# A change to a kernel

A Trainium2 kernel in raw Bass. Each change is traced through the code before it is run; then its result is given, and at the end why.

## The inputs

From the reference program:

~~~python
D_MODEL = 1024
BATCH = 1
SEQ = 1024
DEPTH = 1
CHUNK = 64
D_MIX = D_MODEL
D_MLSTM = D_MIX // 2
D_POOL = D_MIX - D_MLSTM
N_MLSTM_HEADS = 4
HEAD_DIM = D_MLSTM // N_MLSTM_HEADS
POOL_WINDOWS = (2, 4, 8, 16)
N_POOL_GROUPS = len(POOL_WINDOWS)
POOL_GROUP_DIM = D_POOL // N_POOL_GROUPS
CONV_WIDTH = 4
D_FF = 4 * D_MODEL
OFF_Q = 0
OFF_K = OFF_Q + D_MLSTM
OFF_V = OFF_K + D_MLSTM
OFF_G = OFF_V + D_MLSTM
OFF_O = OFF_G + 2 * N_MLSTM_HEADS
OFF_P = OFF_O + D_MLSTM
D_IN = OFF_P + D_POOL
ALPHA = (2.0 * DEPTH) ** 0.25
BETA = (8.0 * DEPTH) ** -0.25
LN_EPS = 1e-5
_first_inputs = first_inputs
_narrow_inputs = first_inputs
N_META = 16
Q_BLOCK = 128
D_CONV = 512
CONV_WIDTH_2 = 31
N_HEADS = 8
QK_NOPE = 64
QK_ROPE = 32
V_HEAD = 64
D_ATTN = N_HEADS * V_HEAD
Q_LORA = 384
KV_LORA = 256
ROPE_THETA = 10000.0
D_MIX_2 = D_CONV + D_ATTN
D_IN_2 = 2 * D_CONV + Q_LORA + KV_LORA + QK_ROPE
D_FF_2 = 2816
FFN_CONV_WIDTH = 3
EPS = 1e-6
NEG = -1e30
D_MIX_3 = 2 * D_MODEL
def setup_inputs(seed=0):
    out = dict(first_inputs(seed))
    for name, value in second_inputs(seed + 1).items():
        if name != "x":
            out[name + "_2"] = value
    for name, value in third_inputs(seed + 2).items():
        if name != "x":
            out[name + "_3"] = value
    return out
def setup_inputs(seed=0):
    import zlib
    import numpy as np
    out = dict(_drawn_inputs(seed))
    spreads = {}
    factors = {}
    for name, (base, spread) in spreads.items():
        noise = np.random.default_rng([zlib.crc32(name.encode()), seed]).standard_normal(out[name].shape)
        drawn = base * np.exp(spread * noise) if base else spread * noise
        out[name] = __import__('jax').numpy.asarray(drawn.astype(out[name].dtype))
    for name, factor in factors.items():
        out[name] = (out[name] * factor).astype(out[name].dtype)
    return out
~~~

## The kernel

This version passes the check below. Parts that the changes do not touch are left out, as marked.

~~~python
from contextlib import ExitStack
import numpy as np
import concourse.bass as bass
from concourse import mybir
P = 128
S = 1024
D = 1024
DC = D // P
META = 16
WIDE = 1044
F32, F32R = mybir.dt.float32, mybir.dt.float32r
ACT, ALU, AX = mybir.ActivationFunctionType, mybir.AluOpType, mybir.AxisListType
ALPHA = 2.0 ** 0.25
LN_EPS, EPS = 1e-5, 1e-6
BLOCKS = 8
TWO = [(0, 512), (512, 512)]
THREE = [(0, 348), (348, 348), (696, 348)]
FFN2 = [(14, 342), (356, 342), (698, 342)]
H1, FF1 = 4, 32
OFF_G, OFF_O, OFF_P = 1536, 1544, 2056
CONV1 = 4
H2, QK, NOPE, ROPE = 8, 96, 64, 32
CONV2, FF2, CONV3 = 31, 22, 3
# ... lines 24 to 30 stand in the diff
N_TILES = -(-N_BLOCKS // BLOCKS)
VECTORS = [
# ... lines 33 to 47 left out
        self.key, self.first, self.width, self.cols = key, first, width, cols
        self.slot, self.freed, self.done, self.tiles = slot, (slot, freed), None, 0
class Lane:
    def __init__(self, e, own):
        self.e, self.own, self.tail, self.seen = e, own, None, {}
    def wait_ge(self, stream, value):
        if self.seen.get(stream.name, 0) < value:
            self.seen[stream.name] = value
            self.e.wait_ge(stream.sem, stream.base + value)
    def settle(self):
        if self.tail is not None:
            self.wait_ge(*self.tail)
    def mark(self, ins, inc):
# ... lines 61 to 64 left out
        stream = inc or self.own
# ... lines 66 to 68 left out
    def tt(self, out, a, b, op, inc=None):
        self.mark(self.e.tensor_tensor(out, a, b, op), inc)
    def ts(self, out, a, s1, s2, op0, op1, inc=None):
        if s2 is None:
            self.mark(self.e.tensor_scalar(out, a, s1, None, op0), inc)
        else:
            self.mark(self.e.tensor_scalar(out, a, s1, s2, op0, op1), inc)
    def stt(self, out, a, s, b, op0, op1, inc=None):
        self.mark(self.e.scalar_tensor_tensor(out, a, s, b, op0, op1), inc)
    def scan(self, out, a, b, first, op0, op1, inc=None):
        self.mark(self.e.tensor_tensor_scan(out, a, b, first, op0, op1), inc)
    def reduce(self, out, a, op, inc=None, negate=False):
        self.mark(self.e.tensor_reduce(out, a, AX.X, op, negate=negate), inc)
    def reciprocal(self, out, a, inc=None):
        self.mark(self.e.reciprocal(out, a), inc)
    def dcopy(self, out, a, inc=None):
        self.mark(self.e.tensor_copy(out, a), inc)
    def memset(self, out, value, inc=None):
        self.mark(self.e.memset(out, value), inc)
    def act(self, out, a, func, bias=0.0, scale=1.0, accum=None, inc=None):
        if accum is None:
            self.mark(self.e.activation(out, a, func, bias=bias, scale=scale), inc)
        else:
            self.mark(self.e.activation(out, a, func, bias=bias, scale=scale, accum_out=accum), inc)
    def copy(self, out, a, inc=None):
        self.mark(self.e.copy(out, a), inc)
    def mm(self, products, inc, transpose=False):
        for out, lhsT, rhs, start, stop in products:
            if transpose:
                ins = self.e.transpose(out, lhsT, rhs)
            else:
                ins = self.e.matmul(out, lhsT, rhs, start=start, stop=stop, skip_group_check=True)
        self.mark(ins, inc)
# ... lines 102 to 104 left out
def advance(steps, n):
    for _ in range(n):
        if next(steps, None) is None:
            return
def drain(steps):
    for _ in steps:
        pass
def block_of(name, k, cols):
    return (name, k * P, P, [(0, cols, P)] if isinstance(cols, int) else cols)
def halves_of(t):
    return t.rearrange("p (a b) -> p a b", a=2)
def thirds_of(t):
    return t.rearrange("p (a b) -> p a b", a=3)
class Core:
# ... lines 119 to 122 left out
        self.w_hi = [sb(f"w_hi{i}", [P, BLOCKS, P], F32R) for i in range(3)]
        self.w_lo = [sb(f"w_lo{i}", [P, BLOCKS, P], F32R) for i in range(3)]
        self.w_landed = [self.s(f"w_landed{i}") for i in range(3)]
        self.w_rounded, self.w_ready = self.s("w_rounded"), self.s("w_ready")
# ... lines 127 to 129 left out
        self.blocks, self.tile_used, self.tiles_done = [], [], 0
        self.products, self.finished, self.at = {}, [], {}
        self.cast_next, self.load_next = 0, 0
        self.x_plain = self.same_place("x_plain", [P, 2, DC, WIDE])
        self.x_hi = sb("x_hi", [P, DC, WIDE], F32R)
        self.x_lo = sb("x_lo", [P, DC, WIDE], F32R)
# ... lines 136 to 139 left out
        self.ones = sb("ones", [P, P])
        self.head_row = sb("head_row", [H1, H1, P])
        self.tiny = sb("tiny", [P, 4])
        self.ps = ctx.enter_context(nc.psum_tensor("psum", [P, 8, 512], F32))
        self.const, self.ones_set = self.s("constants_landed"), self.s("ones_set")
        self.hi = lambda k: self.x_hi[:, k, :]
        self.lo = lambda k: self.x_lo[:, k, :]
    def s(self, name):
        if name not in self.streams:
            self.streams[name] = Stream(self.ctx.enter_context(self.nc.semaphore(name)), name)
        return self.streams[name]
# ... lines 151 to 159 left out
    def column(self, name, i):
        c = VCOL[name] + i
        return self.vec[:, c:c + 1]
    def real(self, m):
        return self.res[:, m, META:META + S]
    def claim(self, key, width, cols, parts=1):
        before = []
        if width != self.kind:
            before = [(s, n) for s, n in zip(self.slots, self.slot_uses)]
            self.kind, self.turn = width, 0
        at = self.turn % (4 if width == 1 else 2)
        self.turn += 1
        before.append((self.slots[at], self.slot_uses[at]))
        self.slot_uses[at] += parts
        p = Product(key, at * width, width, cols, self.slots[at], self.slot_uses[at])
        assert key not in self.products, key
        self.products[key] = p
        return p, before
    def view(self, p, rows=slice(0, P)):
        return self.ps[rows, p.first:p.first + p.width, 0:p.cols]
    def product(self, t, key, chunks, hi, lo, pieces, ready, parts=1):
        p, before = self.claim(key, len(pieces), pieces[0][1], parts)
        block0 = len(self.blocks)
        self.blocks += chunks
        for stream, value in before:
            t.wait_ge(stream, value)
        for i, (t0, m) in enumerate(pieces):
# ... lines 187 to 211 left out
        before = []
# ... lines 213 to 218 left out
        assert key not in self.products, key
        self.products[key] = p
        return p, before
    def three(self, t, out, w, x, first, last):
        whi, wlo = w
        xhi, xlo = x
        t.e.matmul(out, whi, xhi, start=first, stop=False, skip_group_check=True)
        t.e.matmul(out, whi, xlo, start=False, stop=False, skip_group_check=True)
        return t.e.matmul(out, wlo, xhi, start=False, stop=last, skip_group_check=True)
    def close(self, t, ins, p, used):
        if used or p:
            t.mark(ins, self.pe_products)
        if used:
            self.tile_used.append((self.pe_products, self.pe_products.count))
            self.tiles_done += 1
        if p:
            p.tiles, p.done = self.tiles_done, (self.pe_products, self.pe_products.count)
            self.finished.append(p)
# ... lines 237 to 239 left out
        for i, (t0, m) in enumerate(pieces):
# ... lines 241 to 253 left out
    def moving_product(self, t, key, chunks, hi, lo, starts, ready):
        tile, at = divmod(len(self.blocks), BLOCKS)
        assert at == 0 and len(chunks) == BLOCKS
        self.blocks += chunks
        w_hi, w_lo = [w[tile % 3][:, :, :].rearrange("p a b -> p (a b)") for w in (self.w_hi, self.w_lo)]
        t.wait_ge(self.w_ready, 4 * tile + 4)
        for n, t0 in enumerate(starts):
# ... lines 261 to 263 left out
            for k in range(len(hi)):
# ... lines 265 to 270 left out
                ins = t.e.matmul(out, x_lo, w_hi[:, cols], start=False, stop=last_k, skip_group_check=True)
                self.close(t, ins, p if last_k else None, last_k and n == len(starts) - 1)
                yield True
    def label(self, name):
        self.at[name] = (self.tiles_done, len(self.finished))
# ... lines 276 to 295 left out
    def load(self, d, tiles_done):
        while self.load_next < min(tiles_done + 6, N_TILES):
            n = self.load_next
            if n >= 3:
                d.wait_ge(self.w_ready, 4 * (n - 2))
            d.dma(self.w_raw[n % 3][:, :, :], self.dram["w"][n], self.w_landed[n % 3])
            self.load_next += 1
    def root_guess(self, a, out, sums, n, eps, inc):
        a.act(out, sums, ACT.Ln, bias=self.tiny[:, 0:1] if eps == LN_EPS else self.tiny[:, 1:2], scale=1.0 / n)
        a.settle()
        a.act(out, out, ACT.Exp, scale=-0.5, inc=inc)
    def root_newton(self, v, out, scratch, sums, n, eps, inc=None, sums_taken=None):
# ... lines 308 to 313 left out
        v.tt(out, out, scratch, ALU.mult, inc=inc)
# ... lines 315 to 317 left out
class HalfNorm:
# ... lines 319 to 321 left out
        self.total, self.summed, self.mean = s("norm_total"), s("norm_summed"), s("norm_mean")
        self.centred, self.square, self.squares_summed = s("norm_centred"), s("norm_square"), s("norm_squares_summed")
        self.guess, self.scaled = s("norm_guess"), s("norm_scaled")
    def pe_sum(self, t, u, total):
        i = u % 2
        t.wait_ge(self.total, u + 1)
        t.wait_ge(self.k.ones_set, 1)
        t.mm([(self.k.ps[:, 4 + i, :], self.k.ones[:, :], total, True, True)], self.summed)
    def pe_square(self, t, u, k, square):
        t.wait_ge(self.square, 8 * u + k + 1)
        t.mm([(self.k.ps[:, 6 + u % 2, :], self.k.ones[:, :], square, k == 0, k == 7)], self.squares_summed)
    def act_mean(self, a, u, mean):
        a.wait_ge(self.summed, u + 1)
        a.act(mean, self.k.ps[:, 4 + u % 2, :], ACT.Copy, scale=1.0 / D, inc=self.mean)
    def act_square(self, a, u, k, x, squares):
        n = len(squares)
        a.wait_ge(self.centred, 8 * u + k + 1)
        a.wait_ge(self.squares_summed, 8 * u + max(k - n + 1, 0))
        a.act(squares[k % n], x, ACT.Square, inc=self.square)
    def dve_centre(self, v, u, k, x, mean):
        v.wait_ge(self.mean, u + 1)
        v.tt(x, x, mean, ALU.subtract, inc=self.centred)
    def act_guess(self, a, u, root, eps):
        a.wait_ge(self.squares_summed, 8 * u + 8)
        self.k.root_guess(a, root, self.k.ps[:, 6 + u % 2, :], D, eps, self.guess)
    def dve_root(self, v, u, root, tmp, eps):
        v.wait_ge(self.guess, u + 1)
# ... lines 349 to 354 stand in the diff
                 for j in range(4 * half + 4)]
    ORDER = [0, 1, 2, 4, 5, 6, 7, 3]
# ... lines 357 to 422 left out
        k, ps = self.k, self.k.ps
        advance(fill, self.FILL[0])
        k.label(("attend", h))
        for r, row in enumerate((self.row_m, self.row_am)):
# ... lines 427 to 449 left out
        for i, (half, j, t0, w) in enumerate(self.BLOCKS_OF):
# ... lines 451 to 476 left out
        k, ps = self.k, self.k.ps
# ... lines 478 to 533 left out
        k, ps = self.k, self.k.ps
# ... lines 535 to 559 left out
        sums = ps[:, 6:8, :]
# ... lines 561 to 578 left out
        a.act(e_row, e_row, ACT.Exp, scale=-1.0)
        a.settle()
        a.wait_ge(k.ones_set, 1)
        a.act(e_row, e_row, ACT.Ln, bias=k.tiny[0:4, 2:3], inc=self.softplus)
# ... lines 583 to 647 left out
    def dve_attend(self, v, h):
        k, ps = self.k, self.k.ps
# ... lines 650 to 659 left out
        for i, (half, j, t0, w) in enumerate(self.BLOCKS_OF):
# ... lines 661 to 669 left out
            total = self.hbuf[:, t0:half * 512 + 512]
# ... lines 671 to 690 left out
    def dve(self, v):
        k, ps, work = self.k, self.k.ps, self.work
# ... lines 693 to 703 left out
        B, M, AM = self.row_b[0:4, 0:S], self.row_m[0:4, 0:S], self.row_am[0:4, 0:S]
# ... lines 705 to 721 left out
        v.tt(B, i_row, A, ALU.subtract, inc=self.rows)
        v.settle()
        v.scan(M, one_row, B, 0.0, ALU.mult, ALU.max, inc=self.rows)
        v.settle()
        v.tt(AM, A, M, ALU.add, inc=self.rows)
# ... lines 727 to 735 left out
        for i, c in enumerate(self.ORDER):
# ... lines 737 to 739 left out
            else:
                g = c - 4
                v.stt(halves_of(k.x_lo[:, c, 0:S]), ps[:, 4 + 2 * (g % 2):6 + 2 * (g % 2), :], k.column("pool_scale", g),
# ... lines 743 to 749 stand in the diff
        self.kept = ExitStack()
        self.total2 = core.sbuf("squares_2", [P, WIDE], ctx=self.kept)
        with ExitStack() as ctx:
            with ExitStack() as inner:
                self.h_hi = core.sbuf("h1_hi", [P, 6, S], F32R, ctx=inner)
                self.h_lo = core.sbuf("h1_lo", [P, 6, S], F32R, ctx=inner)
                self.tmp = core.sbuf("h1_tmp", [P, 2, S], ctx=inner)
                self.total = core.sbuf("total_1", [P, S], ctx=inner)
# ... lines 758 to 765 stand in the diff
        self.events = [(j, 0) for j in range(4)] + [(j, 1) for j in range(4)] + [(j, None) for j in range(4, FF1)]
# ... lines 767 to 773 stand in the diff
        d.wait_ge(self.mixer.m_ready, 8)
        for i in range(4):
            d.dma(k.res[:, 2 * i:2 * i + 2, META:META + S], dram["x"][2 * i:2 * i + 2].rearrange("k p t -> p k t"), self.x_again[i])
        k.load(d, k.at["norm 2"][0])
# ... lines 778 to 784 stand in the diff
            d.dma(dram["spill_2"][:, :, c0:c1], k.res[:, :, c0:c1], self.h0_spilled)
    def h_done(self, j):
        return self.event[(j, 1) if j < 4 else (j, None)] + 1
    def pe_out_first(self, t):
        k, m_ready, products = self.k, self.mixer.m_ready, []
        for m in range(3):
# ... lines 791 to 793 left out
            p, before = k.claim(("out1", 0, m), 1, 512)
            for stream, value in before:
                t.wait_ge(stream, value)
            products.append((p, tile))
        for n, c in enumerate(self.ORDER):
            t.wait_ge(m_ready, n + 1)
            for p, tile in products:
                t.wait_ge(k.w_ready, 4 * tile + n // 2 + 1)
                w = k.w_hi[tile % 3][:, n, :], k.w_lo[tile % 3][:, n, :]
                ins = k.three(t, k.ps[:, p.first, :], w, (k.x_hi[:, c, 0:512], k.x_lo[:, c, 0:512]), n == 0, n == 7)
                if n == 7:
                    k.close(t, ins, p, True)
    def pe_out(self, t, i, first=0):
# ... lines 807 to 810 left out
                                      TWO[i:i + 1], lambda c, _: [(m_ready, c + 1)])
    def pe_hidden(self, t, j, half):
# ... lines 813 to 820 stand in the diff
                                      TWO if half is None else TWO[half:half + 1], lambda c, i: [(self.h_ready, self.h_done(ks[c]))])
    def pe_norm(self, t, u, squares, fill, n, name):
# ... lines 823 to 835 left out
    def pe(self, t):
# ... lines 837 to 841 left out
        fill = self.pe_out(t, 1)
# ... lines 843 to 848 left out
        fill = rows(0)
        self.pe_norm(t, 1, self.squares, fill, self.NORM1[1], "1")
        drain(fill)
        k.label(("apply 1", 1))
        drain(rows(1))
        k.label(("group", 0))
        for g in range(FF1 // 4 - 1):
            for j in range(4 * g + (4 if g == 0 else 2), 4 * g + 6):
                drain(self.pe_hidden(t, j, None))
            drain(self.pe_project(t, g))
            k.label(("group", g + 1))
        for j in range(FF1 - 2, FF1):
            drain(self.pe_hidden(t, j, None))
# ... lines 862 to 872 stand in the diff
            if p.key[0] != "ff1":
# ... lines 874 to 880 left out
            a.wait_ge(*p.done)
            a.wait_ge(self.h_ready, e - 1)
# ... lines 883 to 889 stand in the diff
        i, cols = u % 2, slice(512 * (u % 2), 512 * (u % 2) + 512)
        self.norm.act_mean(a, u, mean)
        self.act_products(a, ("sum " + name, i))
        self.act_products(a, ("mean " + name, i))
        for c in range(8):
            self.norm.act_square(a, u, c, self.k.real(c)[:, cols], squares)
            self.act_products(a, ("square " + name, i, c))
        self.norm.act_guess(a, u, root, eps)
        for c in range(8):
            a.wait_ge(self.norm.scaled, 8 * u + c + 1)
            apply(c, cols, self.k.real(c)[:, cols])
            self.act_products(a, ("apply " + name, i, c))
    def act(self, a):
        k = self.k
        self.act_at = [len(k.finished[:k.at["mixed"][1]])]
        def apply_1(c, cols, x):
            a.act(x, x, ACT.Identity, bias=k.column("ln1_b", c))
            a.settle()
            a.wait_ge(*k.products["out1", cols.start // 512, 7].done)
# ... lines 909 to 913 left out
        for g in range(FF1 // 4):
            self.act_products(a, ("group", g))
# ... lines 916 to 939 stand in the diff
            if p.key[0] == "out1":
# ... lines 941 to 943 left out
                v.wait_ge(*p.done)
# ... lines 945 to 947 left out
            elif p.key[0] == "ff1":
# ... lines 949 to 952 left out
                v.wait_ge(*p.freed)
# ... lines 954 to 973 left out
    def dve_norm(self, v, u, mean, root, tmp, name, gain, eps, split):
        i, cols = u % 2, slice(512 * (u % 2), 512 * (u % 2) + 512)
# ... lines 976 to 990 left out
    def dve(self, v):
# ... lines 992 to 1003 left out
        v.wait_ge(*k.products["ff1", FF1 - 1, None].done)
        v.settle()
# ... lines 1006 to 1031 stand in the diff
class Mixer2:
    TAPS = dict(gate=[(0, 0), (1, 5), (1, 5), (1, 5)], a=(5, 5, 5, 0), row=(4, 5, 4, 5, 5), rot=2, kv=1, q=2)
# ... lines 1034 to 1037 left out
    STEPS, LAST_STEP = 91, 140
    def __init__(self, core, ffn):
        self.k, self.ffn, s = core, ffn, core.s
        self.total = ffn.total2
# ... lines 1042 to 1049 left out
        self.M = [self.mix[:, i, :] for i in range(8)]
        self.T = T = [core.res[:, i, :] for i in range(8)] + [work[:, i, :] for i in range(3)] + [self.total[:, :]]
        self.rms, self.comp_total, self.sig = T[8], T[9], T[10]
# ... lines 1053 to 1059 left out
        self.keys = [plain[:, 1, 5, :], plain[:, 1, 6, :], plain[:, 1, 7, :]]
        self.q_t = [work[:, WIDE * i:WIDE * i + WIDE] for i in range(2)]
# ... lines 1062 to 1068 stand in the diff
        self.q_rounded = s("queries_rounded")
        self.scored, self.shifted, self.inverted = s("scores_2"), s("softmax_shift"), s("softmax_inverse")
# ... lines 1071 to 1075 left out
        self.h0_back, self.added, self.h_square, self.h_total = [s(f"x_landed{i}") for i in range(4)], s("residual_added"), s("h2_square"), s("h2_total")
        self.n_rounded, self.n_ready = s("ffn_in_rounded"), s("ffn_in_ready")
# ... lines 1078 to 1084 stand in the diff
        d.wait_ge(self.o_out, 3 * H2)
        for i in range(4):
            d.dma(k.res[:, 2 * i:2 * i + 2, :], dram["spill_2"][:, 2 * i:2 * i + 2, :], self.h0_back[i])
    def early_taps(self):
        return sum(sum(x) if isinstance(x, tuple) else x for x in (*self.TAPS["gate"], self.TAPS["a"], self.TAPS["row"], self.TAPS["rot"],
                                                                   self.TAPS["kv"], self.TAPS["q"]))
    def taps(self, c):
        done = [min(x, self.LAST_STEP) * self.STEPS // self.LAST_STEP for x in (c, c + 1)]
# ... lines 1093 to 1108 left out
        for r, (t0, m) in zip(self.u_ring[n], THREE):
# ... lines 1110 to 1112 left out
        k, A, M = self.k, self.A, self.M
# ... lines 1114 to 1117 left out
        for c, (ready, freed) in enumerate(((2, 0), (3, 0), (5, 4), (7, 6))):
# ... lines 1119 to 1143 left out
        k, A, M = self.k, self.A, self.M
# ... lines 1145 to 1189 left out
    def act_u_row(self, a, c):
        a.wait_ge(*self.k.products["q2", 7, 2].done)
        a.wait_ge(*self.k.products["keys", 3, 2].done)
# ... lines 1193 to 1197 left out
    def pe_ones(self, t, key, total, stream, value, inc):
        k = self.k
        p, before = k.claim(key, 3, 348)
        for s, n in before:
            t.wait_ge(s, n)
        t.wait_ge(stream, value)
        t.mm(k.ones_of(total, THREE, range(p.first, p.first + 3)), inc)
    def pe_in(self, t, key, cols):
        drain(self.k.product(t, key, [block_of("w_in_2", c, cols) for c in range(8)], self.k.hi, self.k.lo, THREE,
                             lambda c, i: [(self.ffn.x2_ready, (8 if i else 0) + c + 1)]))
# ... lines 1208 to 1216 stand in the diff
            t.wait_ge(*self.ring_freed[r - 3])
        if freed is None:
            self.copies += 1
            freed = (self.copied, self.copies)
# ... lines 1221 to 1245 left out
        return META if i in (4, 8) else 0
# ... lines 1247 to 1266 left out
        products = [(out[:, c:e], q[0:QK, q0:q0 + P], keys[0:QK, k0 + c:k0 + e], True, e < nk) for c, e in zip(edges, edges[1:])]
# ... lines 1268 to 1273 left out
    def pe_row(self, t, h, p):
# ... lines 1275 to 1277 left out
        products, c = [], 0
        for i in PIECES2[p][2]:
            w = P if i else META
            column = self.neg_max[:, h % 2, i:i + 1] if i else self.neg_max[:, h % 2, 9:10]
# ... lines 1282 to 1284 left out
    def chunk(self, c):
        h, p, b = CHUNKS2[c]
        t0, m, tiles = PIECES2[p]
# ... lines 1288 to 1297 left out
        products = [(out, self.keys[h % 3][0:QK + 1, k0:k0 + rows.stop], self.q_t[h % 2][0:QK + 1, q0:q0 + m], True, not diagonal)]
# ... lines 1299 to 1329 left out
    def pe(self, t):
        k = self.k
# ... lines 1332 to 1339 stand in the diff
        self.pe_ones(t, ("kv rms",), self.comp_total, self.row_total, 1, self.rms_sum)
        for i in (0, 1, 2):
# ... lines 1342 to 1347 left out
        drain(self.pe_values(t))
        drain(self.pe_keys(t, 0))
        drain(self.pe_queries(t, 0))
# ... lines 1351 to 1381 left out
        for freed in self.ring_freed[-3:]:
            t.wait_ge(*freed)
        for n, first in (("uo", 0), ("oo", 4)):
            for m in range(8):
                drain(k.product(t, (n, m), [block_of("w_out_2", first + c, m * P) for c in range(4)],
                                lambda c: k.x_hi[:, first + c, :], lambda c: k.x_lo[:, first + c, :], THREE,
                                lambda c, i: [(self.m_ready, first + c + 1)]))
            if n == "uo":
                self.pe_ones(t, ("o rms",), self.A[3], self.o_total, 3, self.rms_sum)
        k.label("out 2")
# ... lines 1392 to 1405 stand in the diff
        k = self.k
        for n, i in enumerate(rows):
            p = k.products["c", i]
            k.cast(a, p.tiles)
            a.wait_ge(*p.freed)
            a.wait_ge(*k.products["a", 1].freed)
# ... lines 1412 to 1414 left out
    def act_products(self, a, name):
        k = self.k
        for p in k.since(self.act_at, name):
            kind, n, i = p.key if len(p.key) == 3 else (*p.key, None)
            k.cast(a, p.tiles)
            a.wait_ge(*p.done)
# ... lines 1421 to 1447 left out
        r, (t0, m, _) = self.rows[h, p], PIECES2[p]
# ... lines 1449 to 1527 left out
    def act_out_row(self, a, m):
        k = self.k
        a.wait_ge(*k.products["uo" if m < 4 else "oo", 7].done)
        a.act(k.x_hi[:, m, :], k.res[:, m, :], ACT.Copy, scale=k.column("ffn_norm_g_2", m), inc=self.n_rounded)
    def dve_root(self, v, key, out, scratch, nth, n):
        p = self.k.products[key]
        v.wait_ge(self.rms_guess, nth)
        v.settle()
        self.k.root_newton(v, thirds_of(out), thirds_of(scratch), self.k.view(p), n, EPS, sums_taken=p)
# ... lines 1537 to 1555 stand in the diff
        v.wait_ge(self.ffn.h0_spilled, 32)
        v.wait_ge(*p.done)
        v.settle()
        v.tt(thirds_of(self.T[i]), k.view(p), thirds_of(self.rms), ALU.mult, inc=p)
# ... lines 1560 to 1579 left out
    def dve_products(self, v, name):
# ... lines 1581 to 1632 left out
        r, (t0, m, _), h = self.spread_ring[u], PIECES2[u % 3], u // 3
# ... lines 1634 to 1720 left out
class Ffn2:
    RING = 5
    def __init__(self, core, mixer):
        self.k, self.mixer, s = core, mixer, core.s
# ... lines 1725 to 1732 left out
        self.h_rounded, self.h_ready = s("hidden2_rounded"), s("hidden2_ready")
        self.square, self.total = s("x3_square"), s("x3_total")
        self.x3_rounded, self.x3_ready, self.moments = s("x3_rounded"), s("x3_ready"), s("x3_moments")
        self.groups, done = [], 0
        for ks in [list(range(0, 2))] + [list(range(g, g + 4)) for g in range(2, FF2, 4)]:
            ahead = min(ks[-1] + 2, FF2)
            self.groups.append((list(range(done, ahead)), ks))
            done = ahead
# ... lines 1741 to 1743 left out
    def pe(self, t):
        k = self.k
        for g, (js, ks) in enumerate(self.groups):
            for j in js:
                for i in range(2):
                    drain(k.product(t, ("up", j, i), [block_of("w_ffn_up_2", c, i * FF2 * P + j * P) for c in range(8)], k.hi, k.lo, FFN2,
                                    lambda c, _: [(self.mixer.n_ready, c + 1)]))
            for m in range(8):
                drain(k.product(t, ("down", g, m), [block_of("w_ffn_down_2", c, m * P) for c in ks],
# ... lines 1753 to 1755 left out
        t.wait_ge(self.total, 14)
        t.mm(k.ones_of(self.conv[:, 0, :], TWO, (4, 5)), self.moments)
        t.mm(k.ones_of(self.conv[:, 1, :], TWO, (6, 7)), self.moments)
# ... lines 1759 to 1765 stand in the diff
            for j in js:
                for i in range(2):
# ... lines 1768 to 1771 left out
                if j >= self.RING:
                    a.wait_ge(*k.products["down", self.group_of[j - self.RING], 7].done)
                a.copy(self.h_hi[:, j % self.RING, :], self.conv[:, 0, :], inc=self.h_rounded)
            for m in range(8):
                k.cast(a, k.products["down", g, m].tiles)
                if last:
                    x = k.real(m)
                    a.wait_ge(self.h_ready, FF2)
                    a.wait_ge(*k.products["down", g, m].freed)
                    a.wait_ge(self.total, 2 * (m - 1))
# ... lines 1782 to 1785 left out
    def dve(self, v):
        k = self.k
        scratch = self.up[:, :, :].rearrange("p a b -> p (a b)")[:, 0:WIDE]
# ... lines 1789 to 1793 left out
        for g, (js, ks) in enumerate(self.groups):
# ... lines 1795 to 1832 left out
        self.k, self.ffn, self.norm = core, ffn, norm
# ... lines 1834 to 2034 left out
    def act_products(self, a, name):
        k = self.k
        for p in k.since(self.act_at, name):
            k.cast(a, p.tiles)
            n, i = p.key[0], p.key[-1]
            if n in ("v3", "u3", "s3", "bg"):
                out, func = {"v3": (self.M[i % 8], ACT.Gelu), "u3": (self.u_g[i % 2], ACT.Gelu), "s3": (self.s_g[i % 2], ACT.Silu),
                             "bg": (self.g[i % 2], ACT.Silu)}[n]
                a.wait_ge(*p.freed)
                a.act(out, out, func, inc=self.active)
                self.activated[p.key] = self.active.count
        k.cast(a, k.at[name][0])
# ... lines 2047 to 2149 left out
    def act(self, a):
        k, ps = self.k, self.k.ps
        self.act_at, self.activated = [k.at["ffn 2"][1]], {}
        k.cast(a, k.at["ffn 2"][0])
        a.wait_ge(self.ffn.moments, 2)
        k.root_guess(a, halves_of(self.rms), ps[:, 4:6, :], D, EPS, self.guess)
        a.wait_ge(self.x_scaled, 1)
        k.root_guess(a, self.rms2, self.tmp, D, EPS, self.guess)
        self.act_sgu(a)
        self.act_gla(a)
# ... lines 2160 to 2462 left out
    def pe_sum(self, t, i):
        t.wait_ge(self.added, 7 * (i + 1))
        t.mm([(self.k.ps[:, 6 + i, :], self.k.ones[:, :], self.total, True, True)], self.summed)
# ... lines 2466 to 2509 left out
    def act(self, a):
        k = self.k
        self.act_at = [k.at["last sum"][1]]
        k.cast(a, k.at["mix 3"][0])
        self.act_products(a, "half 3")
        a.wait_ge(self.summed, 1)
        k.root_guess(a, self.root(0)[0], k.ps[:, 6, :], D, EPS, self.guess)
        self.act_products(a, "rest 3")
        for c in range(8):
            self.act_products(a, ("post", c))
        self.act_products(a, "end")
        a.wait_ge(self.summed, 2)
        k.root_guess(a, self.root(1)[0], k.ps[:, 7, :], D, EPS, self.guess)
    def dve_products(self, v, name):
        k = self.k
        for p in k.since(self.dve_at, name):
            _, i, m = p.key
            v.wait_ge(self.square, 8 * i + m + 1)
            if m:
                v.settle()
                v.tt(self.total, self.total, self.sq, ALU.add, inc=self.added)
# ... lines 2531 to 2611 left out
def kernel(**inputs):
# ... lines 2613 to 2631 left out
    dram = {k: nc.dram_tensor(f"{k}_dram", v.shape, mybir.dt.from_np(v.dtype), kind="ExternalInput").ap()
            for k, v in arrays.items()}
    dram["w"] = nc.dram_tensor("w_dram", (N_TILES, P, BLOCKS, P), F32, kind="ExternalInput").ap()
    for name in ("spill_2", "spill_3", "spill_a"):
        dram[name] = nc.dram_tensor(name, (P, DC, WIDE), F32).ap()
# ... lines 2637 to 2641 left out
~~~

## The check

Each version is built for the chip and then run in the instruction-level simulator with its race detector on. The run must end, and the outputs must be finite and agree with the reference within bounds. A version can fail by a data race, a semaphore race, a deadlock, NaN or inf, wrong values, a read of memory that it has not written, or a refusal by the build. The simulator fills memory that was never written with NaN and refuses most reads of bytes that still belong to an earlier tile.

## Change 1, to the kernel above

~~~diff
--- before.py
+++ after.py
@@ -24,7 +24,7 @@
 H3, CHUNK = 4, 64
 OFF3 = dict(u=0, v=1024, gate=2048, q=3072, k=3584, bv=4096, bgate=5120, lr=6144)
 N_BLOCKS = (
-    8 * (1 + 4 * 4 + 4) + 2 * 8 * 8 + 2 * 8 * 32 + 2 * 8 * 4
+    8 * (1 + 4 * 4 + 4) + 2 * 8 * 8 + 2 * 8 * 32 + 2 * 8 * 5
     + 8 * 14 + 4 * 2 * 2 + 8 * 3 + 8 * 8 + 3 * 8 * 22
     + 8 * (8 * 3 + 1 + 4 * 6) + 2 * 16 * 8
 )
@@ -349,6 +349,10 @@
         self.k.root_newton(v, root, tmp, self.k.ps[:, 6 + u % 2, :], D, eps)
     def dve_scale(self, v, u, k, x, gain, root):
         v.stt(x, x, self.k.column(gain, k), root, ALU.mult, ALU.mult, inc=self.scaled)
+    def dve_scale_shift(self, v, u, k, x, gain, root, shift):
+        v.stt(x, x, self.k.column(gain, k), root, ALU.mult, ALU.mult)
+        v.settle()
+        v.ts(x, x, self.k.column(shift, k), None, ALU.add, None, inc=self.scaled)
 class Mixer1:
     FILL = (24, 1, 8, 7)
     BLOCKS_OF = [(half, j, max(half * 512, j * P), (half + 1) * 512 - max(half * 512, j * P)) for half in range(2)
@@ -743,7 +747,7 @@
                       halves_of(k.x_hi[:, c, 0:S].bitcast(F32)), ALU.mult, ALU.subtract, inc=self.m_ready)
 class Ffn1:
     NORM1 = ((3, 2, 3), (3, 2, 1))
-    NORM2 = (2, 1, 1)
+    NORM2 = (3, 2, 2, 6)
     ORDER = Mixer1.ORDER
     def __init__(self, core, mixer, norm):
         self.k, self.mixer, self.norm, s = core, mixer, norm, core.s
@@ -758,8 +762,9 @@
             plain = core.sbuf("h1_plain", [P, 2, 6, S], ctx=ctx)
         halves = lambda part, slot: [plain[:, part, slot, 512 * i:512 * i + 512] for i in range(2)]
         self.mean, self.root, self.root_tmp, *self.squares = halves(1, 4) + halves(1, 5) + halves(0, 4)
-        own = [h for part in range(2) for slot in (2, 3) for h in halves(part, slot)]
-        self.mean2, self.root2, self.root_tmp2, self.squares2, self.part2 = own[0], own[1], own[2], own[3:6], own[6:8]
+        self.root2b = self.total[:, 0:512]
+        self.mean2, self.root2, *self.part2 = [self.tmp[:, i, 512 * j:512 * j + 512] for i in range(2) for j in range(2)]
+        *self.squares2, self.root_tmp2 = [core.x_plain[:, 1, c, META + 512:META + S] for c in range(4)]
         self.x_again = [s(f"x_landed{i}") for i in range(4)]
         self.x1_rounded, self.x1_ready = s("x1_rounded"), s("x1_ready")
         self.h_squared, self.h_rounded, self.h_ready = s("hidden_squared"), s("hidden_rounded"), s("hidden_ready")
@@ -767,7 +772,9 @@
         self.event = {e: i for i, e in enumerate(self.events)}
         self.meta, self.edge_rounded, self.edge_ready = s("meta_landed"), s("edge_rounded"), s("edge_ready")
         self.edge_square, self.x2_rounded, self.x2_ready = s("edge_square"), s("x2_rounded"), s("x2_ready")
-        self.x2_square, self.x2_total, self.h0_spilled = s("x2_square"), s("x2_total"), s("h0_spilled")
+        self.x2_square, self.x2_summed, self.h0_spilled = s("x2_square"), s("x2_summed"), s("h0_spilled")
+        self.edge_summed = s("edge_summed")
+        self.x2_squares = [self.part2[0], self.part2[1]] + [self.total2[:, META + 512 * i:META + 512 * i + 512] for i in range(2)]
     def sp(self, d):
         k, dram = self.k, self.k.dram
         k.load(d, k.at["mixed"][0])
@@ -778,7 +785,7 @@
         d.wait_ge(*k.products["ff1", FF1 - 1, None].done)
         d.dma(k.res[:, :, 0:META], dram["meta"], self.meta)
         for i in range(2):
-            k.load(d, k.at["apply 2", i][0])
+            k.load(d, k.at["norm 2 done"][0])
             d.wait_ge(self.meta, 16)
             d.wait_ge(self.x2_ready, 8 * i + 8)
             c0, c1 = (0, META + 512) if i == 0 else (META + 512, WIDE)
@@ -813,8 +820,10 @@
         pieces = TWO if half is None else TWO[half:half + 1]
         yield from self.k.product(t, ("ff1", j, half), [block_of("w_ff1", c, j * P) for c in range(8)], self.k.hi, self.k.lo, pieces,
                                   lambda c, i: [(self.x1_ready, 8 * (i if half is None else half) + c + 1)])
+    def rows_of(self, g):
+        return range(4 * g, 4 * g + 4) if g < 6 else range(24, 26) if g == 6 else range(26, 32)
     def pe_project(self, t, g, half=None):
-        ks = range(4 * g, 4 * g + 4)
+        ks = self.rows_of(g)
         for m in range(8):
             yield from self.k.product(t, ("ff2", g, m, half), [block_of("w_ff2", c, m * P) for c in ks],
                                       lambda c: self.h_hi[:, ks[c] % 6, :], lambda c: self.h_lo[:, ks[c] % 6, :],
@@ -862,11 +871,37 @@
         k.label("norm 2")
         drain(self.pe_project(t, 7, 0))
         k.label("project 7")
+        t.wait_ge(self.edge_square, 1)
+        t.wait_ge(self.norm.scaled, 16)
+        t.mm([(k.ps[:, 7, 0:META], k.ones[:, :], self.part2[0][:, META * c:META * c + META], c == 0, c == 7) for c in range(8)],
+             self.edge_summed)
         fill = self.pe_project(t, 7, 1)
-        for i in range(2):
-            self.pe_norm(t, 2 + i, self.squares2, fill, self.NORM2, "2")
-            drain(fill)
-            k.label(("apply 2", i))
+        self.norm.pe_sum(t, 2, self.total[:, 0:512])
+        advance(fill, self.NORM2[0])
+        k.label(("sum 2", 0))
+        advance(fill, self.NORM2[1])
+        k.label(("mean 2", 0))
+        for c in range(8):
+            advance(fill, self.NORM2[2])
+            k.label(("square 2", 0, c))
+            self.norm.pe_square(t, 2, c, self.squares2[c % 3])
+        for c in range(5):
+            advance(fill, self.NORM2[3])
+            if c == 4:
+                drain(fill)
+            k.label(("apply 2", 0, c))
+            if c > 1:
+                self.pe_next_square(t, 0, c - 2)
+        self.norm.pe_sum(t, 3, self.total[:, 512:1024])
+        for c in (3, 4, 5):
+            self.pe_next_square(t, 0, c)
+        for c in range(8):
+            self.norm.pe_square(t, 3, c, self.squares2[c % 3])
+        k.label("norm 2 done")
+    def pe_next_square(self, t, half, c):
+        n = 8 * half + c
+        t.wait_ge(self.x2_square, n + 1)
+        t.mm([(self.k.ps[:, 6 + half, :], self.k.ones[:, :], self.x2_squares[n % 4], c == 0, c == 7)], self.x2_summed)
     def act_products(self, a, name):
         k = self.k
         for p in k.since(self.act_at, name):
@@ -883,7 +918,8 @@
             a.act(halves_of(r) if half is None else r, k.view(p) if half is None else k.ps[:, p.first, 0:512], ACT.Relu, inc=p)
             a.wait_ge(self.h_squared, e + 1)
             if j >= 6:
-                a.wait_ge(*k.products["ff2", (j - 6) // 4, 7, None].done)
+                group = next(g for g in range(8) if j - 6 in self.rows_of(g))
+                a.wait_ge(*k.products["ff2", group, 7, None].done)
             a.copy(h, r, inc=self.h_rounded)
         k.cast(a, k.at[name][0])
     def act_norm(self, a, u, squares, mean, root, name, eps, apply):
@@ -916,24 +952,43 @@
         self.act_products(a, "norm 2")
         a.wait_ge(self.meta, 16)
         a.wait_ge(*k.products["ff1", FF1 - 1, None].done)
+        a.wait_ge(self.h_ready, self.h_done(FF1 - 1))
         for c in range(8):
             a.act(k.x_hi[:, c, 0:META], k.res[:, c, 0:META], ACT.Copy, scale=k.column("mix_norm_g_2", c), inc=self.edge_rounded)
         a.act(self.part2[0][:, 0:8 * META].rearrange("p (k t) -> p k t", k=8), k.res[:, :, 0:META], ACT.Square, inc=self.edge_square)
         self.act_products(a, "project 7")
-        def apply_2(c, cols, x):
-            a.act(x, x, ACT.Identity, bias=k.column("ln2_b", c))
-            a.settle()
+        a.wait_ge(self.edge_summed, 1)
+        a.copy(self.total2[:, 0:META], k.ps[:, 7, 0:META])
+        def apply_2(half, c):
+            cols = slice(512 * half, 512 * half + 512)
+            x, n = k.real(c)[:, cols], 8 * half + c
+            a.wait_ge(self.norm.scaled, 16 + n + 1)
+            if half == 0:
+                a.act(x, x, ACT.Identity, bias=k.column("ln2_b", c))
+                a.settle()
             a.act(k.x_hi[:, c, META + cols.start:META + cols.stop], x, ACT.Copy, scale=k.column("mix_norm_g_2", c), inc=self.x2_rounded)
-            n = 8 * (cols.start // 512) + c
-            if c == 0:
-                a.wait_ge(self.edge_ready, 9)
-                a.act(self.total2[:, META + cols.start:META + cols.stop], x, ACT.Square, inc=self.x2_square)
-            else:
-                a.wait_ge(self.x2_total, 7 * (n // 8) + max(c - 2, 0))
-                a.act(self.part2[c % 2], x, ACT.Square, inc=self.x2_square)
-        for i in range(2):
-            self.act_norm(a, 2 + i, self.squares2, self.mean2, self.root2, "2", LN_EPS, apply_2)
-            self.act_products(a, ("apply 2", i))
+            a.wait_ge(self.x2_summed, n - 3)
+            a.act(self.x2_squares[n % 4], x, ACT.Square, inc=self.x2_square)
+        self.norm.act_mean(a, 2, self.mean2)
+        self.act_products(a, ("sum 2", 0))
+        self.act_products(a, ("mean 2", 0))
+        for c in range(8):
+            self.norm.act_square(a, 2, c, k.real(c)[:, 0:512], self.squares2)
+            self.act_products(a, ("square 2", 0, c))
+        self.norm.act_guess(a, 2, self.root2, LN_EPS)
+        for c in range(5):
+            apply_2(0, c)
+            self.act_products(a, ("apply 2", 0, c))
+        self.norm.act_mean(a, 3, self.mean2)
+        apply_2(0, 5)
+        for c in range(8):
+            self.norm.act_square(a, 3, c, k.real(c)[:, 512:1024], self.squares2)
+        self.norm.act_guess(a, 3, self.root2b, LN_EPS)
+        self.act_products(a, "norm 2 done")
+        apply_2(0, 6)
+        apply_2(0, 7)
+        for c in range(8):
+            apply_2(1, c)
     def dve_products(self, v, name):
         k = self.k
         for p in k.since(self.dve_at, name):
@@ -1006,26 +1061,50 @@
         v.memset(k.res[:, :, META + S:WIDE], 0.0)
         for x in (k.x_hi, k.x_lo):
             v.memset(x[:, :, META + S:WIDE].bitcast(F32), 0.0)
-        v.memset(self.total2[:, META + S:WIDE], 0.0)
         for c in range(8):
             v.wait_ge(self.edge_rounded, c + 1)
             v.stt(k.x_lo[:, c, 0:META], k.res[:, c, 0:META], k.column("mix_norm_g_2", c), k.x_hi[:, c, 0:META].bitcast(F32),
                   ALU.mult, ALU.subtract, inc=self.edge_ready)
-        v.wait_ge(self.edge_square, 1)
-        v.reduce(self.total2[:, 0:META], self.part2[0][:, 0:8 * META].rearrange("p (k t) -> p t k", k=8), ALU.add, inc=self.edge_ready)
         self.dve_products(v, "project 7")
-        def split_2(c, cols, x):
-            n = 8 * (cols.start // 512) + c
-            real = slice(META + cols.start, META + cols.stop)
-            v.wait_ge(self.x2_rounded, n + 1)
-            v.stt(k.x_lo[:, c, real], x, k.column("mix_norm_g_2", c), k.x_hi[:, c, real].bitcast(F32), ALU.mult, ALU.subtract, inc=self.x2_ready)
-            if c:
-                v.wait_ge(self.x2_square, n + 1)
-                v.settle()
-                v.tt(self.total2[:, real], self.total2[:, real], self.part2[c % 2], ALU.add, inc=self.x2_total)
-        for i in range(2):
-            self.dve_norm(v, 2 + i, self.mean2, self.root2, self.root_tmp2, "2", "ln2_g", LN_EPS, split_2)
-            self.dve_products(v, ("apply 2", i))
+        def row(half, c):
+            return k.real(c)[:, 512 * half:512 * half + 512]
+        def scale_2(half, c):
+            self.norm.dve_scale(v, 2 + half, c, row(half, c), "ln2_g", (self.root2, self.root2b)[half])
+        def shift_2(half, c):
+            self.norm.dve_scale_shift(v, 2 + half, c, row(half, c), "ln2_g", (self.root2, self.root2b)[half], "ln2_b")
+        def split_2(half, c):
+            real = slice(META + 512 * half, META + 512 * half + 512)
+            v.wait_ge(self.x2_rounded, 8 * half + c + 1)
+            v.stt(k.x_lo[:, c, real], row(half, c), k.column("mix_norm_g_2", c), k.x_hi[:, c, real].bitcast(F32), ALU.mult, ALU.subtract,
+                  inc=self.x2_ready)
+        v.settle()
+        self.dve_products(v, ("sum 2", 0))
+        self.dve_products(v, ("mean 2", 0))
+        for c in range(8):
+            self.norm.dve_centre(v, 2, c, row(0, c), self.mean2)
+            self.dve_products(v, ("square 2", 0, c))
+        v.settle()
+        self.norm.dve_root(v, 2, self.root2, self.root_tmp2, LN_EPS)
+        scale_2(0, 0)
+        for c in range(5):
+            scale_2(0, c + 1)
+            split_2(0, c)
+            self.dve_products(v, ("apply 2", 0, c))
+        split_2(0, 5)
+        for c in range(8):
+            self.norm.dve_centre(v, 3, c, row(1, c), self.mean2)
+        scale_2(0, 6)
+        scale_2(0, 7)
+        v.settle()
+        self.norm.dve_root(v, 3, self.root2b, self.root_tmp2, LN_EPS)
+        shift_2(1, 0)
+        split_2(0, 6)
+        shift_2(1, 1)
+        split_2(0, 7)
+        for c in range(8):
+            if c < 6:
+                shift_2(1, c + 2)
+            split_2(1, c)
 PIECES2 = [(0, 400, (0, 1, 2, 3)), (400, 384, (4, 5, 6)), (784, 256, (7, 8))]
 CHUNKS2 = [(h, p, b) for h in range(H2) for p, (_, _, tiles) in enumerate(PIECES2) for b in range(tiles[-1] + 1)]
 A_HEAD = len(CHUNKS2) // H2
@@ -1062,7 +1141,7 @@
         self.keys_r, self.q_r = [core.x_hi[:, 5 + i, :] for i in range(2)], core.x_hi[:, 7, :]
         self.A = [self.u_pad[:, c, 0:WIDE] for c in range(4)]
         self.rope_landed, self.rms_sum, self.rms_guess = s("rope_landed"), s("rms_sum"), s("rms_guess")
-        self.gate_sig = s("gate_sigmoid")
+        self.gate_sig, self.gate_scaled = s("gate_sigmoid"), s("gate_scaled")
         self.row_square, self.row_total = s("latent_square"), s("latent_total")
         self.part, self.p_rounded, self.p_ready = s("latent_normed"), s("latent_rounded"), s("latent_ready")
         self.heads_set = s("heads_buffers_set")
@@ -1078,7 +1157,7 @@
     def sp(self, d):
         k, dram = self.k, self.k.dram
         d.wait_ge(self.ffn.h0_spilled, 32)
-        d.wait_ge(self.ffn.x2_total, 14)
+        d.wait_ge(self.rms_guess, 1)
         d.dma(self.rope_t, dram["rope"], self.rope_landed)
         k.load(d, k.at["mix 2"][0])
         d.wait_ge(self.weighed, len(CHUNKS2))
@@ -1208,9 +1287,36 @@
         self.k.label(key)
     def pe_gate(self, t, c):
         self.pe_in(t, ("gate", c), 512 + c * P)
-        if c == 0:
-            self.pe_ones(t, ("rms",), self.total, self.ffn.x2_total, 14, self.rms_sum)
         self.pe_in(t, ("a", c), c * P)
+    def pe_first(self, t):
+        k, x2_ready, products = self.k, self.ffn.x2_ready, []
+        for name, col in (("gate", 512), ("a", 0)):
+            tile, at = divmod(len(k.blocks), BLOCKS)
+            assert at == 0
+            k.blocks += [block_of("w_in_2", c, col) for c in range(8)]
+            p, before = k.claim((name, 0), 3, 348)
+            for stream, value in before:
+                t.wait_ge(stream, value)
+            products.append((p, tile))
+        def step(p, tile, i, c):
+            t.wait_ge(k.w_ready, 4 * tile + c // 2 + 1)
+            t0, m = THREE[i]
+            w = k.w_hi[tile % 3][:, c, :], k.w_lo[tile % 3][:, c, :]
+            return k.three(t, k.ps[:, p.first + i, 0:m], w, (k.hi(c)[:, t0:t0 + m], k.lo(c)[:, t0:t0 + m]), c == 0, c == 7)
+        for c in range(8):
+            t.wait_ge(x2_ready, c + 1)
+            for p, tile in products:
+                step(p, tile, 0, c)
+            if c > 5:
+                self.ffn.pe_next_square(t, 0, c)
+        for c in range(8):
+            t.wait_ge(x2_ready, 8 + c + 1)
+            for p, tile in products:
+                step(p, tile, 1, c)
+                ins = step(p, tile, 2, c)
+                if c == 7:
+                    k.close(t, ins, p, True)
+            self.ffn.pe_next_square(t, 1, c)
     def pe_ring(self, t, freed=None):
         r = len(self.ring_freed)
         if r >= 3:
@@ -1332,8 +1438,9 @@
         self.ring_freed, self.copies, self.items, self.u_ring = [], 0, 0, []
         self.rows, self.chunk_ring, self.sums_ring, self.spread_ring = {}, [], [], []
         branch = self.pe_branch(t)
-        for c in range(2):
-            self.pe_gate(t, c)
+        self.pe_first(t)
+        k.label(("a", 0))
+        self.pe_gate(t, 1)
         for i in (3, 4):
             self.pe_in(t, ("c", i), 1024 + i * P)
         self.pe_in(t, ("rot",), [(64, 1664, 32), (96, 1680, 16), (112, 1664, 16)])
@@ -1392,14 +1499,26 @@
         self.pe_ones(t, ("h rms",), self.T[8], self.h_total, 7, self.rms_sum)
     def act_root(self, a, key, out, nth, n):
         p = self.k.products[key]
-        a.wait_ge(self.rms_sum, nth)
+        a.wait_ge(self.rms_sum, nth - 1)
         self.k.root_guess(a, thirds_of(out), self.k.view(p), n, EPS, self.rms_guess)
+    def rms_parts(self):
+        return [(lambda x: halves_of(x[:, META:META + S]), self.k.ps[:, 6:8, :]), (lambda x: x[:, 0:META], self.total[:, 0:META])]
     def act_gate(self, a, c):
         p = self.k.products["gate", c]
         self.k.cast(a, p.tiles)
         if c == 0:
-            self.act_root(a, ("rms",), self.rms, 1, D)
-        a.wait_ge(*p.freed)
+            for name, out in (("gate", self.sig), ("a", self.u_pad[:, 0, CONV2 - 1:])):
+                p = self.k.products[name, 0]
+                a.wait_ge(*p.done)
+                a.copy(thirds_of(out), self.k.view(p), inc=p)
+            a.wait_ge(self.ffn.x2_summed, 16)
+            for cols, sums in self.rms_parts():
+                a.act(cols(self.rms), sums, ACT.Ln, bias=self.k.tiny[:, 1:2], scale=1.0 / D)
+            a.settle()
+            a.act(self.rms[:, 0:META + S], self.rms[:, 0:META + S], ACT.Exp, scale=-0.5, inc=self.rms_guess)
+            a.wait_ge(self.gate_scaled, 1)
+        else:
+            a.wait_ge(*p.freed)
         a.act(self.sig, self.sig, ACT.Sigmoid, inc=self.gate_sig)
         self.k.cast(a, self.k.products["a", c].tiles)
     def act_squares(self, a, rows):
@@ -1537,19 +1656,39 @@
     def dve_gate(self, v, c, branch):
         k = self.k
         p = k.products["gate", c]
-        v.wait_ge(*p.done)
         if c == 0:
-            self.dve_root(v, ("rms",), self.rms, self.M[2], 1, D)
-        v.settle()
-        v.tt(thirds_of(self.sig), k.view(p), thirds_of(self.rms), ALU.mult, inc=p)
+            all_of = slice(0, META + S)
+            root, scratch = self.rms[:, all_of], self.M[2][:, all_of]
+            v.wait_ge(self.rms_guess, 1)
+            v.memset(self.rms[:, META + S:WIDE], 1.0)
+            v.settle()
+            v.tt(scratch, root, root, ALU.mult)
+            v.settle()
+            for cols, sums in self.rms_parts():
+                v.stt(cols(self.M[2]), sums, D * EPS, cols(self.M[2]), ALU.add, ALU.mult)
+            v.settle()
+            v.ts(scratch, scratch, -0.5 / D, 1.5, ALU.mult, ALU.add)
+            v.settle()
+            v.tt(root, root, scratch, ALU.mult)
+            v.settle()
+            v.wait_ge(*p.freed)
+            v.tt(self.sig, self.sig, self.rms, ALU.mult, inc=self.gate_scaled)
+        else:
+            v.wait_ge(*p.done)
+            v.settle()
+            v.tt(thirds_of(self.sig), k.view(p), thirds_of(self.rms), ALU.mult, inc=p)
         advance(branch, self.TAPS["gate"][c][0])
         v.wait_ge(self.gate_sig, c + 1)
         v.tt(self.sig, self.sig, self.rms, ALU.mult)
         advance(branch, self.TAPS["gate"][c][1])
         v.settle()
-        p = k.products["a", c]
-        v.wait_ge(*p.done)
-        v.tt(thirds_of(self.u_pad[:, c, CONV2 - 1:]), k.view(p), thirds_of(self.sig), ALU.mult, inc=p)
+        p, u = k.products["a", c], self.u_pad[:, c, CONV2 - 1:]
+        if c == 0:
+            v.wait_ge(*p.freed)
+            v.tt(u, u, self.sig, ALU.mult)
+        else:
+            v.wait_ge(*p.done)
+            v.tt(thirds_of(u), k.view(p), thirds_of(self.sig), ALU.mult, inc=p)
     def dve_row(self, v, i, n):
         k = self.k
         p = k.products["c", i]
@@ -1759,7 +1898,7 @@
     def act(self, a):
         k = self.k
         a.wait_ge(self.mixer.n_ready, 8)
-        a.wait_ge(self.mixer.rms_sum, 5)
+        a.wait_ge(self.mixer.rms_sum, 4)
         k.root_guess(a, thirds_of(self.rms[:, :]), k.view(k.products["h rms",]), D, EPS, self.guess)
         for g, (js, ks) in enumerate(self.groups):
             last = g == len(self.groups) - 1
~~~

### Trace

1. Hunks in order.
 - N_BLOCKS: the term `2 * 8 * 4` becomes `2 * 8 * 5`.
 - HalfNorm gains `dve_scale_shift`.
 - Ffn1 buffers: `mean2`, `root2`, `part2` move into `self.tmp`. `root2b` lies in `self.total[:, 0:512]`. `squares2` and `root_tmp2` lie in `x_plain[:, 1, 0..3, 528:1040]`. `x2_squares` is two `part2` halves and two `total2` halves.
 - SP: the label becomes "norm 2 done".
 - `rows_of`: group 6 has 2 rows, group 7 has 6.
 - PE: an edge sum in bank 7, unrolled norm 2, and x2 squares summed on PE in banks 6 and 7.
 - ACT and DVE: matching schedules.
 - Mixer2: `pe_first`, banks 0-2 and 3-5, rms from banks 6 and 7, `gate_scaled`, rms_sum counts lowered by one, and the rope wait moved to `rms_guess`.

2. Block count. Split ff1 rows repeat 8*4 = 32 blocks, and the split group 7 repeats 8*6 = 48. The sum is 80 = 2*8*5. Every stretch before `pe_first` is a multiple of 8 blocks (group 6 gives 16, group 7 gives 48 twice), so `assert at == 0` holds.

3. Hidden ring of 6. j = 30 and 31 reuse the slots of 24 and 25, freed by group 6. j = 26..29 wait for 20..23, in group 5. Rows 26..31 fill all six slots. Six-row products straddle weight tiles; `product` is partly left out, but straddling is likely supported, and each half here has one piece.

4. Is `tmp` still in use when ACT writes the edge squares? The last readers are DVE's h_lo instructions for j = 31. The added `a.wait_ge(self.h_ready, self.h_done(FF1 - 1))` precedes the write and covers the later mean2 and root2 writes as well.

5. `x_plain[:, 1, c]` appears from its shape and `same_place` to share bytes with x_lo row c. Does split_2 overwrite squares2? Half 0 writes columns 16..527, while squares2 begins at 528. Half 1 writes 528..1039 only after DVE passed guess 4, and ACT raised that after `squares_summed` 32, so PE has read the last square. The x1 contents are dead after ff1 31, for which ACT and DVE both wait. The tail memset covers 1040..1043.

6. `mean2` is rewritten for u = 3 after ACT has seen centred 24. `root2` must survive until scale_2(0, 6) and (0, 7); half 1 uses root2b. `total[:, 0:512]` was read by PE's sum for u = 2, and ACT waited for that through `summed` 3.

7. Fill: 8 products of 6 steps, 48 in all. The labels give 3, 5, 7..21, then 27, 33, 39, 45, then the drain. Product m = 4 starts at step 25 and needs m = 0 freed; m = 0 ended at step 6 and DVE takes it in "square 2", c = 0. m = 7 starts at step 43 and needs m = 3, ended at 24, taken at "apply 2", c = 0. DVE reaches that after x2_rounded 1, with no PE dependence on later fill.

8. x2 squares. ACT waits `x2_summed` n - 3 before overwriting slot n % 4: n = 4 needs 1, which PE issues after label c = 2. n = 5 needs 2, issued before the second `pe_sum`. n = 6 needs 3. n = 10 needs 7, issued in `pe_first` at c = 6 after x2_ready 7. DVE reaches split(0, 6) after shift(1, 0), which needs only guess 4. n = 12 needs 9, issued after x2_ready 9, whose split needs only x2_rounded 9. n = 15 needs 12, PE's square (1, 3) after x2_ready 12. No cycle forms.

9. Scaled counts: half 0 raises 17..24 in row order, half 1 raises 25..32 from the `ts`. ACT waits 16 + n + 1, which matches. In half 1 the bias is added by DVE and ACT omits it. split(1, 7) reads its row after x2_rounded 16, behind scaled 32.

10. PSUM. Bank 7 holds the edge sum after scaled 16; ACT copies it before its u = 3 squares, which PE awaits before `start` there. Bank 6 is restarted for x2 after scaled 17, behind DVE's Newton read. Bank 7 is restarted after x2_square 9, behind the u = 3 root. `pe_first` enters banks 3-5 after ACT read the means in 4 and 5, because it follows squares that wait on the centred rows.

11. Does `scale_2(0, 0)` read root2 too early? `dve_root` ends in `root_newton`, whose last product is shown while lines 315-317 are left out, and no settle stands between. The DRAIN does not make a same-engine read-after-write safe, as the Trainium skill on VectorE says. Whether the helper settles is not printed; the old `dve_norm` is left out too. This stays open and counts as residual risk.

12. SP loads for "norm 2 done", where the stage's tile count T is final, as it was at the old ("apply 2", 0). Loading T+5 waits for the cast of T+2, which by the code's pattern needs no spill. T and T+1 serve `pe_first`. The rope DMA waits `rms_guess` 1, later than all sixteen sums; these need no further load.

13. Gate 0. ACT copies banks 0-2 into sig and 3-5 into u_pad after `done`, freeing both slots. At that moment PE may still run square (1, 7), which reads `total2`'s second half; the copies do not touch it. Reads of `part2[1]` (n = 13) precede the close. DVE waits both `freed` counts before reading the copies.

14. RMS. Columns 16..1039 come from banks 6 and 7, 0..15 from `total2`. The removed zero tail is replaced by `memset(..., 1.0)` on rms 1040..1043. Newton: (sums + D*EPS) * root², times -0.5/D, plus 1.5, is correct. sig becomes sigmoid(gate*rms)*rms, as before. DVE's `stt` takes one PSUM input, which is legal. Banks 6 and 7 have later users in left-out code; from c3 on, claims wait for gate 1's release, behind these reads.

15. Counts: the first rms_sum is gone, so `nth - 1` and 4 fit; rms_guess keeps its first increment. The `("a", 0)` product is now freed by ACT before u is final; the visible waiter uses `("a", 1)`, whose DVE release comes later in order. Any waiter on ("a", 0) in left-out lines cannot be checked.

16. No printed line yields a certain fault. The riskiest new access is squares2 in x_lo's second half, closed by the `squares_summed` 32 to guess 4 chain. The remaining risk is a race at the unsettled root or at a left-out reader of u_pad. The forecast is a pass.

Verdict before the run: it passes the check (chance of passing: 77 in 100).

### Result

The version passed the check. It also gave the right result on a Trainium2 chip.

## Why change 1 passed

A near version failed with a data race:

~~~text
RaceCondition: Single-core race (core 0)
WRITE(work_2) without proper synchronization with prior op READ(h1_tmp) which is PE instruction #4813, but this WRITE is only synchronized with PE instructions through #4787.
Prior Instruction I-5706 :  PE Matmult wait:S[x2_square]>=13 out=[dt.float32@psum_set+3584:[[4096, 128], [1, 512]]] in=[dt.float32@h1_tmp_set+1024:[[2048, 128], [1, 512]], dt.float32@ones_set:[[128, 128], [1, 128]]] start_tensor_calc=False stop_tensor_calc=False tile_size=(128, 128) tile_position=(0, 0)  update:S[x2_summed]++1
Current Instruction I-22266 : DVE Memset out=[dt.float32@work_2_set+1040:[[3132, 128], [1, 4]]] mode=Const constant=1065353216  update:S[dve_steps]++1
~~~

From that version to this one:

~~~diff
--- before.py
+++ after.py
@@ -1660,6 +1660,6 @@
             all_of = slice(0, META + S)
             root, scratch = self.rms[:, all_of], self.M[2][:, all_of]
+            v.wait_ge(self.rms_guess, 1)
             v.memset(self.rms[:, META + S:WIDE], 1.0)
-            v.wait_ge(self.rms_guess, 1)
             v.settle()
             v.tt(scratch, root, root, ALU.mult)
~~~

The easiest place to break was `v.memset(self.rms[:, META + S:WIDE], 1.0)`. `self.rms` is `T[8]`, row 0 of `work`, so the write is columns 1040 to 1043 of `work_2`. By the message those bytes were `h1_tmp`, which this change reuses for `part2`, two of the four `x2_squares` slots.

The named PE matmul waits `x2_square` >= 13, so n = 12, slot 0, `part2[0]`, and writes bank 7 (3584 / 512). In the near version the memset stood before `v.wait_ge(self.rms_guess, 1)`, and DVE was ordered with PE only through #4787, while the read is #4813.

Now the wait comes first. ACT raises `rms_guess` after `a.wait_ge(self.ffn.x2_summed, 16)`, so all sixteen square matmuls have completed.

ACT's Ln writes to `rms` sit behind the same count. Its earlier copy into `sig`, also in `work`, waits for `done`, marked after square (1, 6) is issued. PE matmuls complete in program order, as the Trainium skill's page on TensorE says, so the reads for n = 12 and 13 are over.

The message shows the rule: when one engine writes new data on reused bytes, it needs a chain that covers the old tile's last reader on another engine.

The trace in hindsight. The forecast was right. The pass was reached without testing the riskiest write: step 14 names the `memset(..., 1.0)` but not whose bytes it takes, and step 16 ranks `squares2` highest instead. Step 13 came near with "Reads of `part2[1]` (n = 13) precede the close", for the copies only. Step 12 used the `rms_guess` chain for the rope DMA alone. The result settles the doubt of step 11 (root read after `root_newton`) and of step 15 (a left-out waiter on `("a", 0)`) as far as the check sees. Steps 3, 4, 7, 11, 14 and 15 rest partly on left-out lines.

To carry over. When scratch moves into a buffer whose bytes a later stage reallocates, check that stage's first write on each engine, small memsets too, against the scratch's last reader, and find the wait before it that covers that reader.
